# A change to a kernel

A Trainium2 kernel in raw Bass. Each change is traced through the code before it is run; then its result is given, and at the end why.

## The inputs

From the reference program:

~~~python
D_MODEL = 1024
BATCH = 1
SEQ = 256
DEPTH = 1
CHUNK = 64
Q_BLOCK = 128
EPS = 1e-6
CONV_WIDTH = D_MODEL
CONV_K = 3
N_HEADS = D_MODEL // 128
QK_NOPE = 128
QK_ROPE = 64
QK_HEAD = QK_NOPE + QK_ROPE
V_HEAD = D_MODEL // N_HEADS
Q_LORA = (3 * D_MODEL) // 8
KV_LORA = D_MODEL // 4
ROPE_BASE = 10000.0
COL_SIZES = (CONV_WIDTH, CONV_WIDTH, CONV_WIDTH, Q_LORA, KV_LORA, QK_ROPE, D_MODEL, D_MODEL)
D_IN_ALL = sum(COL_SIZES)
COL_SPLITS = tuple(int(v) for v in np.cumsum(COL_SIZES)[:-1])
N_GROUPS = 4
EXPERTS_PER_GROUP = 8
N_EXPERTS = N_GROUPS * EXPERTS_PER_GROUP
TOP_K = 2
D_EXPERT = D_MODEL // 4
kernel_name = 'hybrid_conv_mla_hmoe_block'
_drawn_inputs = setup_inputs
def setup_inputs(seed: int = 0) -> dict:
    key = jax.random.key(seed)
    ks = jax.random.split(key, 24)
    f32 = jnp.float32
    nrm = lambda k, shape, s: jax.random.normal(k, shape, f32) * s
    L = DEPTH
    x = jax.random.normal(ks[0], (BATCH, SEQ, D_MODEL), f32)
    c = jax.random.normal(ks[1], (BATCH, D_MODEL), f32)
    offsets = jax.random.randint(ks[2], (BATCH, 1), 0, 4096, dtype=jnp.int32)
    positions = (offsets + jnp.arange(SEQ, dtype=jnp.int32)[None, :]).astype(jnp.int32)
    return {
        'x': x,
        'c': c,
        'positions': positions,
        'w_ada': nrm(ks[3], (L, D_MODEL, 6 * D_MODEL), D_MODEL ** -0.5),
        'b_ada': nrm(ks[4], (L, 6 * D_MODEL), 0.01),
        'norm1_g': 1.0 + nrm(ks[5], (L, D_MODEL), 0.02),
        'w_in': nrm(ks[6], (L, D_MODEL, D_IN_ALL), D_MODEL ** -0.5),
        'conv_w': nrm(ks[7], (L, CONV_K, CONV_WIDTH), CONV_K ** -0.5),
        'q_a_norm_g': 1.0 + nrm(ks[8], (L, Q_LORA), 0.02),
        'w_q_b': nrm(ks[9], (L, Q_LORA, N_HEADS * QK_HEAD), Q_LORA ** -0.5),
        'kv_a_norm_g': 1.0 + nrm(ks[10], (L, KV_LORA), 0.02),
        'w_kv_b': nrm(ks[11], (L, KV_LORA, N_HEADS * (QK_NOPE + V_HEAD)), KV_LORA ** -0.5),
        'q_norm_g': 1.0 + nrm(ks[12], (L, QK_HEAD), 0.02),
        'k_norm_g': 1.0 + nrm(ks[13], (L, QK_HEAD), 0.02),
        'w_o': nrm(ks[14], (L, D_MODEL, D_MODEL), D_MODEL ** -0.5),
        'norm2_g': 1.0 + nrm(ks[15], (L, D_MODEL), 0.02),
        'w_router_group': nrm(ks[16], (L, D_MODEL, N_GROUPS), D_MODEL ** -0.5),
        'b_router_group': nrm(ks[17], (L, N_GROUPS), 0.01),
        'w_router_expert': nrm(ks[18], (L, D_MODEL, N_EXPERTS), D_MODEL ** -0.5),
        'b_router_expert': nrm(ks[19], (L, N_EXPERTS), 0.01),
        'w_exp_gate': nrm(ks[20], (L, N_GROUPS, EXPERTS_PER_GROUP, D_MODEL, D_EXPERT), D_MODEL ** -0.5),
        'w_exp_up': nrm(ks[21], (L, N_GROUPS, EXPERTS_PER_GROUP, D_MODEL, D_EXPERT), D_MODEL ** -0.5),
        'w_exp_down': nrm(ks[22], (L, N_GROUPS, EXPERTS_PER_GROUP, D_EXPERT, D_MODEL), D_EXPERT ** -0.5),
    }
def setup_inputs(seed=0):
    import zlib
    import numpy as np
    out = dict(_drawn_inputs(seed))
    spreads = {}
    factors = {'q_a_norm_g': 8.0,
     'kv_a_norm_g': 8.0,
     'q_norm_g': 8.0,
     'k_norm_g': 8.0,
     'b_router_group': 24.895,
     'b_router_expert': 19.973,
     'norm2_g': 4.406}
    for name, (base, spread) in spreads.items():
        noise = np.random.default_rng([zlib.crc32(name.encode()), seed]).standard_normal(out[name].shape)
        drawn = base * np.exp(spread * noise) if base else spread * noise
        out[name] = __import__('jax').numpy.asarray(drawn.astype(out[name].dtype))
    for name, factor in factors.items():
        out[name] = (out[name] * factor).astype(out[name].dtype)
    return out
~~~

## The kernel

This version passes the check below. Parts that the changes do not touch are left out, as marked.

~~~python
from contextlib import ExitStack
import concourse.bass as bass
from concourse import mybir
F32 = mybir.dt.float32
I32 = mybir.dt.int32
U32 = mybir.dt.uint32
F32R = mybir.dt.float32r
ACT = mybir.ActivationFunctionType
ALU = mybir.AluOpType
AX_X = mybir.AxisListType.X
PI = 3.14159265358979
P = 128
D = 1024
T = 256
KT = D // P
TT = T // P
HEADS = 8
NOPE, ROPE = 128, 64
QK = NOPE + ROPE
QL, KVL = 384, 256
GROUPS, PER_GROUP = 4, 8
EXPERTS = GROUPS * PER_GROUP
FF = 256
SLOTS = 2 * T
WIN = 32
EPS = 1e-6
LOW = -1.0e30
# ... lines 28 to 36 stand in the diff
        out[name] = (at, width)
        at += width
    return out, at
# ... lines 40 to 45 stand in the diff
LAT_TILES_ALL = LAT_TILES + 1
LAT_PART = 2 * LAT_TILES_ALL * P
CONV_COLS = KT * 5 * P
# ... lines 49 to 51 left out
MIX_COLS = (WQR_AT + 3 * 2 * ROPE, WQR_AT)
CONV_TILE = KT * P
SMALL_W_COLS = MIX_COLS[0] - CONV_COLS
# ... lines 55 to 69 stand in the diff
WO_EARLY = KT * EARLY * P
WORK = 1552 + 2 * 2048
MAGIC = 1.5 * 2.0 ** 23
def block_kernel(nc, xT_d, pos_d, small_d, const_d, ada_d, lat_d, mix_even_d, mix_odd_d, wo_d, ex_d, out_d):
    with ExitStack() as ctx:
        def sb(name, shape, dt=F32):
            return ctx.enter_context(nc.sbuf_tensor(name, shape, dt))
        def sem(name):
            return ctx.enter_context(nc.semaphore(name))
        ps = ctx.enter_context(nc.psum_tensor("ps", [P, 8, 512], F32))
        wex = sb("wex", [P, BIG_COLS])
# ... lines 81 to 89 stand in the diff
        xT = sb("xT", [P, KT, T])
        act2 = sb("act2", [P, 2 * KT, T])
# ... lines 92 to 112 stand in the diff
            a = work_at[0]
            work_at[0] += cols
# ... lines 115 to 144 left out
        sel_both = piece(4 * WIN).rearrange("p (c t n) -> p c t n", c=2, t=TT)
        rows_sb = piece(T)
        xw = piece(KT * WIN).rearrange("p (k n) -> p k n", k=KT)
# ... lines 148 to 154 stand in the diff
        lg = piece(72).rearrange("p (t n) -> p t n", t=TT)
        g_work = piece(4 * 8).rearrange("p (a t n) -> p a t n", a=4, t=TT)
# ... lines 157 to 172 left out
        def place_gu(place, k):
            if place == SPLIT:
                half, at = (split_head, split_tail)[k // (KT // 2)], k % (KT // 2)
                return half[:, 2 * FF * at:2 * FF * (at + 1)]
            return (ex_place[place] if place < SPLIT else last_gu)[:, 2 * FF * k:2 * FF * (k + 1)]
        last_down = xT.rearrange("p m n -> p (m n)")
# ... lines 179 to 187 stand in the diff
        def co(name, parts=P):
            a, w = CONST[name]
# ... lines 190 to 195 stand in the diff
        wo_end_landed, wo_late_landed, early_done = sem("wo_end_landed"), sem("wo_late_landed"), sem("early_done")
# ... lines 197 to 201 left out
        ada_done = sem("ada_done")
        gu_landed = [sem(f"gu_landed{s}") for s in range(EX_SLOTS)]
        down_landed = [sem(f"down_landed{s}") for s in range(EX_SLOTS)]
# ... lines 205 to 213 left out
        qk_ready, qr_ready, v_ready = sem("qk_ready"), sem("qr_ready"), sem("v_ready")
        sq_ready, sq_joined, v_copied, qx_ready = sem("sq_ready"), sem("sq_joined"), sem("v_copied"), sem("qx_ready")
# ... lines 216 to 229 left out
        w_tok_ready, slot_tok_ready, spread_ready, spread_copied = sem("w_tok_ready"), sem("slot_tok_ready"), sem("spread_ready"), sem("spread_copied")
        scale_in = sem("scale_in")
        sq_sums_copied = sem("sq_sums_copied")
        bank_done, residual_in = sem("bank_done"), sem("residual_in")
        ada_copied, ada_turned = sem("ada_copied"), sem("ada_turned")
        mod_ready = sem("mod_ready")
        xw_ready, gu_ready, gu_copied, gu_turned = sem("xw_ready"), sem("gu_ready"), sem("gu_copied"), sem("gu_turned")
        silu_done, act_done, down_ready = sem("silu_done"), sem("act_done"), sem("down_ready")
        sel_pair, sel_ready, comb_half, comb_pair, comb_ready, pool_turn, pool_step = (sem("sel_pair"), sem("sel_ready"), sem("comb_half"), sem("comb_pair"), sem("comb_ready"), sem("pool_turn"), sem("pool_step"))
        rows_ready, rows_copied, rows_turned = sem("rows_ready"), sem("rows_copied"), sem("rows_turned")
        y_step, y_copied, combined = sem("y_step"), sem("y_copied"), sem("combined")
        out_even, out_odd, out_stored = sem("out_even"), sem("out_odd"), sem("out_stored")
# ... lines 242 to 246 left out
        def _(sp):
            sp.dma_start(small[:, 0:SMALL_FIRST], small_d[:, 0:SMALL_FIRST]).then_inc(small_landed, 16)
            sp.dma_start(xT[:], xT_d).then_inc(x_landed, 16)
# ... lines 250 to 252 left out
            def ada_half_load(n, half):
                at = slice(half * ADA_COLS // 2, (half + 1) * ADA_COLS // 2)
                sp.dma_start(ex_place[n][:, at], ada_d[n][:, at]).then_inc((ada_landed, ada_rest_landed)[half][n], 16)
            def gu_load(s, e):
                if s == SPLIT:
                    sp.dma_start(split_head, ex_d[e][:, 0:GU_COLS // 2]).then_inc(gu_landed[s], 16)
                    sp.dma_start(split_tail[:, 0:GU_COLS // 2], ex_d[e][:, GU_COLS // 2:GU_COLS]).then_inc(gu_landed[s], 16)
                else:
                    sp.dma_start((ex_place[s] if s < SPLIT else last_gu)[:, 0:GU_COLS], ex_d[e][:, 0:GU_COLS]).then_inc(gu_landed[s], 16)
            def gu_half_load(s, e, half):
                at = slice(half * GU_COLS // 2, (half + 1) * GU_COLS // 2)
# ... lines 264 to 270 stand in the diff
                sp.dma_start(split_tail, ex_d[e][:, GU_COLS // 2:]).then_inc(gu_landed[s], 16)
                sp.sem_inc(down_landed[s], 16)
            def head_load(s, e):
                sp.dma_start(split_head, ex_d[e][:, 0:GU_COLS // 2]).then_inc(gu_landed[s], 16)
            def whole_load(s, e):
                if s < SPLIT:
                    sp.dma_start(ex_place[s], ex_d[e]).then_inc(gu_landed[s], 16)
# ... lines 278 to 281 left out
                else:
                    gu_load(s, e)
                    down_load(s, e)
# ... lines 285 to 298 stand in the diff
            def tiles_load(h, first, count, landed):
                at = slice(first * CONV_TILE, (first + count) * CONV_TILE)
                sp.dma_start(conv_w[:, at], (mix_even_d, mix_odd_d)[h % 2][h // 2][:, at]).then_inc(landed, 16)
            def small_w_load(h):
                cols = MIX_COLS[h % 2] - CONV_COLS
                sp.dma_start(small_w[:, 0:cols], (mix_even_d, mix_odd_d)[h % 2][h // 2][:, CONV_COLS:]).then_inc(small_w_landed, 16)
            def wo_load(first, count, landed):
                at = slice(first * CONV_TILE, (first + count) * CONV_TILE)
                sp.dma_start(wo_early_w[:, at], wo_d[:, at]).then_inc(landed, 16)
            def pair_load(j, i):
                sp.dma_start(ada_pair[i % 2], ada_d[4 + j][:, i * ADA_PAIR:(i + 1) * ADA_PAIR]).then_inc(pair_landed[i % 2], 16)
# ... lines 310 to 313 left out
            sp.dma_start(small[:, SMALL_FIRST:], small_d[:, SMALL_FIRST:]).then_inc(router_landed, 16)
# ... lines 315 to 324 left out
            for c in range(HEADS):
# ... lines 326 to 332 left out
                if c + 1 < HEADS:
# ... lines 334 to 348 left out
                    else:
                        wo_load(2, 2, tiles23_landed)
                    sp.wait_ge(zgm_ready, c + 2)
                    if c + 2 < HEADS:
# ... lines 353 to 364 stand in the diff
            sp.wait_ge(early_done, 2)
            last_half_load(0)
# ... lines 367 to 377 stand in the diff
                    down_load(s, following)
                else:
# ... lines 380 to 389 stand in the diff
            for h in range(HEADS):
                half = slice(ROPE * (h % 2), ROPE * (h % 2 + 1))
# ... lines 392 to 397 stand in the diff
            nc.gpsimd.tensor_tensor(win_oh, win_oh, win_oh, ALU.mult).then_inc(pool_step, 1)
            pool.wait_ge(pool_step, 2)
            nc.gpsimd.tensor_scalar(win_oh, win_oh, float(WIN * WIN // 4), None, ALU.is_lt).then_inc(scale_in, 1)
            pool.wait_ge(spread_copied, 2)
            pool.sem_inc(comb_ready, 1)
            pool.sem_inc(comb_pair, 1)
            pool.wait_ge(table_ready, 1)
            with pool.Fori(0, windows_before(pool, EXPERTS)) as n:
                pool.wait_ge(comb_pair, n + 1)
                pool.wait_ge(comb_ready, n + 1)
                pool.sem_inc(pool_turn, 1)
                for c in range(2):
                    rows = slice(c * T, (c + 1) * T)
                    nc.gpsimd.tensor_scalar(comb_both[:, rows], slot_row[:, rows], lane_now, None, ALU.is_equal).then_inc(comb_half, 1)
                pool.wait_ge(comb_half, n * 2 + 2)
# ... lines 413 to 419 stand in the diff
            nc.scalar.activation(c_rep[:], sm("c").unsqueeze(2).broadcast_to([P, KT, WIN]), ACT.Silu).then_inc(c_ready, 1)
# ... lines 421 to 424 left out
            for a in range(2):
                nc.scalar.activation(merged[:, 4 * a:4 * a + 4, :], xT[:, 4 * a:4 * a + 4, :], ACT.Square).then_inc(xsq_ready, 1)
            act.wait_ge(xss_ready, 1)
            nc.scalar.activation(rms[:, 0:T], ps[:, 3, T:2 * T], ACT.Sqrt, bias=eps_1[:], scale=1.0 / (WIN * D)).then_inc(r1_ready, 1)
            for n in range(4):
                act.wait_ge(ada_done, n + 1)
                nc.scalar.copy(merged[:, n, 0:P], ps[:, (0, 5)[n % 2], 0:P]).then_inc(ada_copied, 1)
# ... lines 432 to 450 left out
            for h in range(HEADS):
# ... lines 452 to 479 left out
                nc.scalar.copy(pT, ps[:, 4, 0:P + T]).then_inc(pT_copied, 1)
            act.wait_ge(p_ready, HEADS)
            nc.scalar.activation(stat[:, 14:15], eps_1[:], ACT.Sqrt)
            for a in range(4):
                act.wait_ge(x2_ready, a + 1)
                nc.scalar.activation(x2_sq[a], xT[:, 2 * a:2 * a + 2, :], ACT.Square).then_inc(x2sq_ready, 1)
            act.wait_ge(lgt_ready, 1)
            nc.scalar.copy(sq_sums, ps[:, 7, 0:T]).then_inc(sq_sums_copied, 1)
            act.wait_ge(lg_ready, 1)
            nc.scalar.activation(rs_tok, ps[:, 6, 0:128].rearrange("p (t n) -> p t n", t=TT)[:, :, 36], ACT.Sqrt, bias=eps_1[:], scale=1.0 / D).then_inc(rs_ready, 1)
# ... lines 490 to 498 left out
            act.wait_ge(ediff_ready, 1)
# ... lines 500 to 511 stand in the diff
            with act.Fori(0, windows_before(act, EXPERTS)) as n:
                act.wait_ge(gu_turned, n + 1)
                nc.scalar.activation(silu_t, ps[:, 1, 0:2 * WIN], ACT.Silu).then_inc(silu_done, 1)
# ... lines 515 to 523 stand in the diff
                return nc.tensor.matmul(out, lhsT, rhs, start=start, stop=stop, **kw)
# ... lines 525 to 531 left out
            def ada_half(n, half):
# ... lines 533 to 536 left out
                if half == 1:
                    last.then_inc(ada_done, 1)
            def ada_turn(n):
                pe.wait_ge(ada_copied, n + 1)
                if n == 0:
                    pe.wait_ge(ident_landed, 16)
# ... lines 543 to 621 left out
            def project(m, k):
                w, at = (wo_early_w, EARLY * m + k) if k < EARLY else (wo_late_w, (HEADS - EARLY) * m + k - EARLY)
                return mm(ps[:, WO_BANK[m // 2], (m % 2) * T:(m % 2 + 1) * T], w[:, at * P:(at + 1) * P], merged[:, k, :], k == 0 and m % 2 == 0, k == KT - 1, skip_group_check=True)
            a0 = SMALL["w_router"][0]
            early = [(m, k) for m in range(8) for k in range(EARLY)]
            def project_early(count):
                for m, k in early[:count]:
                    at = EARLY * m + k
# ... lines 630 to 643 left out
            for h in range(HEADS):
# ... lines 645 to 679 left out
                mm(ps[:, 3, 0:T], ones[:], k_sq, True, True).then_inc(kss_ready, 1)
# ... lines 681 to 683 left out
                if h % 2 == 0:
                    pe.wait_ge(qx_ready, h // 2 + 1)
                    mm(ps[:, 1, T:2 * T], co("swap"), q_x, True, True).then_inc(swap_ready, 1)
# ... lines 687 to 697 left out
                mm(ps[:, 3, 0:P], q_r[rope, 0:P], k_r[rope, 0:P], False, True)
# ... lines 699 to 706 stand in the diff
                else:
                    project_early(8)
                if h < GATE_HEAD:
                    pe.wait_ge(ada_copied, h + 5)
                    nc.tensor.transpose(ps[:, 0, P:2 * P], ada_rows, ident).then_inc(ada_turned, 1)
# ... lines 712 to 725 left out
                nc.tensor.transpose(ps[:, 4, 2 * P:3 * P], probs[:, 2 * P:3 * P], ident).then_inc(pT_ready, 1)
# ... lines 727 to 731 left out
            pe.wait_ge(merged_ready, HEADS)
            for a in range(4):
                project(2 * a, HEADS - 1)
                project(2 * a + 1, HEADS - 1).then_inc(wo_ready, 1)
# ... lines 736 to 743 left out
            for a in range(4):
# ... lines 745 to 751 stand in the diff
                    g = (2 * a + i) % 4
                    last = mm(ps[g * WIN:(g + 1) * WIN, 7, 0:T], ones[:, 0:WIN], x2_sq[a][:, i, :], a < 2, a >= 2, skip_group_check=True)
# ... lines 754 to 756 left out
            for t in range(TT):
                mm(ps[:, 6, 64 * t:64 * t + 36], logits_t[:, t * P:(t + 1) * P], co("fold")[:, 0:36], True, True, skip_group_check=True)
            pe.wait_ge(sq_sums_copied, 1)
            for t in range(TT):
# ... lines 761 to 782 stand in the diff
                        last = mm(ps[:, bank, c * T + t * P:c * T + (t + 1) * P], columns[:, c, t:t + 1].broadcast_to([P, P]), ident, True, True)
                last.then_inc(spread_ready, 1)
            def gather(n):
                pe.wait_ge(sel_ready, n + 1)
                for t in range(TT):
                    for q in range(4):
                        last = mm(ps[q * WIN:(q + 1) * WIN, 3, 0:T], sel[:, t, :], h2_rows[:, t, q * T:(q + 1) * T], t == 0, t == TT - 1)
                last.then_inc(rows_ready, 1)
            def turn_rows(n):
# ... lines 792 to 808 stand in the diff
                return pe.Fori(pe.snap(bound_at, min_val=0, max_val=WINDOWS), pe.snap(bound, min_val=1, max_val=WINDOWS))
            def next_bound():
# ... lines 811 to 817 stand in the diff
                    for q in range(4):
# ... lines 819 to 835 stand in the diff
            pe.wait_ge(table_ready, 1)
            pe.reg_mov(bound_at, 0)
            pe.reg_load(bound_next, table[0:1, 1:2])
# ... lines 839 to 841 left out
            for a in range(4):
# ... lines 843 to 866 stand in the diff
            chain = [0, None]
            def step_value(k):
                return k if chain[1] is None else chain[1] + k
            def link(ins):
                chain[0] += 1
                ins.then_inc(dve_step, 1)
                dve.wait_ge(dve_step, step_value(chain[0]))
            v.memset(ones[:], 1.0).then_inc(setup_done, 1)
# ... lines 875 to 880 stand in the diff
            def angles(out, quarter):
# ... lines 882 to 915 left out
            link(v.tensor_scalar(posf, posf, co("inv_freq"), None, ALU.mult))
# ... lines 917 to 969 left out
            for h in range(HEADS):
# ... lines 971 to 996 left out
                else:
# ... lines 998 to 1000 left out
                    w_router = sm("w_router").rearrange("p (k n) -> p k n", k=KT)
                    v.tensor_tensor(w_router, w_router, a12[:, 1, :].unsqueeze(2).broadcast_to([P, KT, 36]), ALU.mult).then_inc(router_ready, 1)
                    v.tensor_tensor(turn_by, ident.unsqueeze(1).broadcast_to([P, KT, P]), a12[:, 1, :].unsqueeze(2).broadcast_to([P, KT, P]), ALU.mult).then_inc(router_ready, 1)
# ... lines 1004 to 1006 left out
                mask = co("mask")
# ... lines 1008 to 1016 left out
                if h < GATE_HEAD:
                    dve.wait_ge(ada_turned, h + 5)
                    v.tensor_tensor(mod[:, 4 * h + 16:4 * h + 20], ps[:, 0, P:2 * P].rearrange("p (a c) -> p a c", c=WIN)[:, :, 0:1].rearrange("p a c -> p (a c)"),
# ... lines 1020 to 1027 stand in the diff
                    v.tensor_tensor(sm("b_router"), sm("b_router"), ps[:, 1, 0:36], ALU.add).then_inc(bias_ready, 1)
                if h + 1 < HEADS:
# ... lines 1030 to 1034 left out
            dve.wait_ge(mod_ready, HEADS)
# ... lines 1036 to 1040 left out
            v.tensor_copy(slot_now, co("slot_no"))
            link(v.tensor_copy(lane_now, co("lane_no")))
# ... lines 1043 to 1047 left out
                last = v.scalar_tensor_tensor(lg[:, t, :], sm("b_router"), rs_tok[:, t:t + 1], ps[:, 6, 64 * t:64 * t + 36], ALU.mult, ALU.add)
# ... lines 1049 to 1066 left out
            v.tensor_tensor(g_work[:, 1], lg_g, top.unsqueeze(2).broadcast_to([P, TT, GROUPS]), ALU.subtract).then_inc(gdiff_ready, 1)
# ... lines 1068 to 1075 left out
            link(last)
            link(v.tensor_copy(best_no, best_at[:, :, 0:2].rearrange("p t c -> p c t")))
# ... lines 1078 to 1088 stand in the diff
            link(v.tensor_scalar(windows, ps[:, 1, 64:96], 1.0, 1.0 / WIN, ALU.max, ALU.mult))
            link(v.tensor_scalar(windows, windows, 0.5 - 0.5 / WIN, MAGIC, ALU.add, ALU.add))
            link(v.tensor_tensor_scan(upto_e[:, 1:E1 + 1], co("less_magic"), windows, 0.0, ALU.add, ALU.add))
# ... lines 1092 to 1106 left out
            v.tensor_tensor(lane_oh.rearrange("p a (b n) -> p a b n", b=2), lane_of.unsqueeze(2).unsqueeze(3).broadcast_to([P, 4, 2, WIN]),
                            co("slot_no").unsqueeze(1).unsqueeze(1).broadcast_to([P, 4, 2, WIN]), ALU.is_equal).then_inc(scale_in, 1)
# ... lines 1109 to 1123 left out
            dve.wait_ge(spread_copied, 2)
            with dve.Fori(0, windows_before(dve, EXPERTS)) as n:
                dve.wait_ge(gu_ready, n + 1)
                v.tensor_scalar(gu_sb, ps[:, 0, 0:P], row_scale[:, bass.ds(n, 1)], None, ALU.mult).then_inc(gu_copied, 1)
# ... lines 1128 to 1130 left out
                v.tensor_tensor(act_t, silu_t, ps[:, 1, 2 * WIN:4 * WIN], ALU.mult).then_inc(act_done, 1)
                dve.wait_ge(rows_turned, n + 2)
                v.tensor_tensor(xw_v, xw_ps, shift2, ALU.add).then_inc(xw_ready, 1)
                dve.wait_ge(sel_pair, n * 2 + 4)
# ... lines 1135 to 1149 stand in the diff
    def put(name, a):
        at, w = CONST[name]
        c[0:a.shape[0], at:at + w] = a
# ... lines 1153 to 1155 left out
    swap = np.zeros((ROPE, ROPE), np.float32)
# ... lines 1157 to 1164 left out
    mask = np.zeros((P, T), np.float32)
# ... lines 1166 to 1168 left out
    fold = np.zeros((P, 37), np.float32)
    for n in range(GROUPS + EXPERTS):
        fold[n, n] = fold[P // 2 + n, n] = 1.0
# ... lines 1172 to 1177 left out
def kernel(**inputs):
# ... lines 1179 to 1186 left out
    def kcols(w):
        return w.reshape(w.shape[0] // P, P, -1).transpose(1, 0, 2).reshape(P, -1)
    small = np.zeros((P, N_SMALL), np.float32)
# ... lines 1190 to 1199 stand in the diff
    put("g_qa", cols(a["q_a_norm_g"][0]))
    put("g_kva", cols(a["kv_a_norm_g"][0]))
    put("gq_nope", a["q_norm_g"][0, :NOPE, None])
    put("gk_nope", a["k_norm_g"][0, :NOPE, None])
    put("gq_rope", np.tile(a["q_norm_g"][0, NOPE:, None], (2, 1)))
    put("gk_rope", np.tile(a["k_norm_g"][0, NOPE:, None], (2, 1)))
# ... lines 1206 to 1215 left out
    for j in range(HEADS):
# ... lines 1217 to 1219 left out
        if j % 2 == 0:
            parts.append(kcols(np.concatenate([a["w_q_b"][0][:, i * QK + NOPE:(i + 1) * QK] for i in (j, j + 1)], axis=1)))
# ... lines 1222 to 1228 stand in the diff
    gate = a["w_exp_gate"][0].reshape(EXPERTS, KT, P, FF)
    up = a["w_exp_up"][0].reshape(EXPERTS, KT, P, FF)
    gate_up = np.concatenate([gate, up], axis=3).transpose(0, 2, 1, 3).reshape(EXPERTS, P, -1)
    down = a["w_exp_down"][0].reshape(EXPERTS, FF // P, P, D).transpose(0, 2, 1, 3).reshape(EXPERTS, P, -1)
    arrays = {
# ... lines 1234 to 1242 left out
        "ex": np.concatenate([gate_up, down], axis=2),
    }
# ... lines 1245 to 1252 stand in the diff
~~~

## The check

Each version is built for the chip and then run in the instruction-level simulator with its race detector on. The run must end, and the outputs must be finite and agree with the reference within bounds. A version can fail by a data race, a semaphore race, a deadlock, NaN or inf, wrong values, a read of memory that it has not written, or a refusal by the build. The simulator fills memory that was never written with NaN and refuses most reads of bytes that still belong to an earlier tile.

## Change 1, to the kernel above

~~~diff
--- before.py
+++ after.py
@@ -28,9 +28,9 @@
 CHUNK = 64
 SMALL_WIDTHS = (("b_ada", 48), ("g1", KT), ("g2", KT), ("c", KT), ("g_qa", 3), ("g_kva", 2),
                 ("gq_nope", 1), ("gk_nope", 1), ("gq_rope", 1), ("gk_rope", 1), ("conv", 3 * KT),
-                ("b_router", 36), ("w_router", KT * 36), ("gate_rows", T))
-CONST_WIDTHS = (("ident", P), ("before", P), ("swap", P), ("slot_no", WIN), ("window_mid", EXPERTS + 2 * T // WIN), ("lane_no", 1), ("mask", T),
-                ("group_no", GROUPS), ("less_magic", EXPERTS), ("fold", 37), ("inv_freq", 1))
+                ("b_router", 36), ("gate_rows", 2 * T), ("w_router", KT * 36))
+CONST_WIDTHS = (("swap", P), ("mask", T), ("before", P), ("slot_no", WIN), ("window_mid", EXPERTS + 2 * T // WIN), ("lane_no", 1),
+                ("group_no", GROUPS), ("less_magic", EXPERTS), ("fold", 37), ("inv_freq", 1), ("ident", P))
 def places(widths):
     at, out = 0, {}
     for name, width in widths:
@@ -40,6 +40,7 @@
 SMALL, N_SMALL = places(SMALL_WIDTHS)
 SMALL_FIRST = SMALL["b_router"][0]
 CONST, N_CONST = places(CONST_WIDTHS)
+IDENT_AT = CONST["ident"][0]
 ADA_ITEMS, ADA_TILES = 12, 4
 ADA_COLS = KT * ADA_TILES * P
 LAT_TILES = 5
@@ -55,15 +56,16 @@
 GU_COLS = 2 * KT * FF
 DOWN_COLS = (FF // P) * D
 EX_SLOTS = 8
-ROUNDS = 4
+ROUNDS = EXPERTS // EX_SLOTS
 OWN = 4
 SPLIT, LAST = 6, 7
-IN_ROUNDS = ROUNDS * LAST
 CHUNK_COLS = 2048
 CONV_AT = 16 * CHUNK_COLS
-ADA_AT = CONV_AT + CONV_COLS + SMALL_W_COLS
+ADA_SUM_AT = CONV_AT + CONV_COLS
 ADA_PAIR = 2 * ADA_TILES * P
-BIG_COLS = ADA_AT + 2 * ADA_PAIR + ADA_TILES * P
+BIG_COLS = CONV_AT + 4 * CHUNK_COLS
+ADA_AT = BIG_COLS - 2 * ADA_PAIR
+HALF = D // 2
 WINDOWS = EXPERTS + SLOTS // WIN
 GATE_HEAD = HEADS - 2
 EARLY = HEADS - 2
@@ -81,9 +83,12 @@
         ex_place = [wex[:, s * (GU_COLS + DOWN_COLS):(s + 1) * (GU_COLS + DOWN_COLS)] for s in range(OWN + 2)]
         last_gu = wex[:, (OWN + 2) * (GU_COLS + DOWN_COLS):(OWN + 2) * (GU_COLS + DOWN_COLS) + GU_COLS]
         conv_w = wex[:, CONV_AT:CONV_AT + CONV_COLS]
-        small_w = wex[:, CONV_AT + CONV_COLS:ADA_AT]
+        with nc.sbuf_tensor("small_w", [P, SMALL_W_COLS], F32) as small_w_tile:
+            small_w = small_w_tile[:]
+        pieces = sb("pieces", [P, 2 * HALF + T], F32R)
+        y_high, y_low, comb = pieces[:, 0:HALF], pieces[:, HALF:2 * HALF], pieces[:, 2 * HALF:]
         ada_pair = [wex[:, ADA_AT + i * ADA_PAIR:ADA_AT + (i + 1) * ADA_PAIR] for i in range(2)]
-        ada_sum = wex[:, ADA_AT + 2 * ADA_PAIR:ADA_AT + 2 * ADA_PAIR + ADA_TILES * P]
+        ada_sum = wex[:, ADA_SUM_AT:ADA_SUM_AT + ADA_TILES * P]
         lat_w = [ex_place[n][:, GU_COLS:GU_COLS + LAT_PART] for n in range(4)]
         wo_early_w = wex[:, CONV_AT:CONV_AT + WO_EARLY]
         wo_late_w = wex[:, ADA_AT:ADA_AT + 2 * ADA_PAIR]
@@ -92,21 +97,20 @@
         hT = act2[:, 0:KT, :]
         merged = act2[:, KT:2 * KT, :]
         h2_rows = merged.rearrange("p (t a) n -> p t (a n)", t=TT)
-        small = sb("small", [P, N_SMALL])
-        const = sb("const", [P, N_CONST])
+        tables = sb("tables", [P, N_SMALL + N_CONST])
+        small, const = tables[:, 0:N_SMALL], tables[:, N_SMALL:]
         ones = sb("ones", [P, P])
         eps_q = sb("eps_q", [P, 1])
         eps_1 = sb("eps_1", [P, 1])
         c_col = sb("c_col", [P, KT])
         mod = sb("mod", [P, 48])
         row_scale = sb("row_scale", [P, WINDOWS])
-        y_high, y_low, comb = (sb(n, [P, T], F32R) for n in ("y_high", "y_low", "comb"))
         zeros = sb("zeros", [P, 1])
         a12 = sb("a12", [P, 2, KT])
         trig = sb("trig", [P, 4 * T])
         cos_t, sin_t = trig[:, 0:T], trig[:, T:2 * T]
         k_rot, k_rope_sq = trig[:, 2 * T:3 * T], trig[:, 3 * T:4 * T]
-        slot_row, y_full = trig[:, 0:2 * T], trig[:, 2 * T:3 * T]
+        slot_row, y_full = trig[:, 0:2 * T], trig[:, 2 * T:]
         work = sb("work", [P, WORK])
         work_at = [0]
         def piece(cols, parts=P):
@@ -148,7 +152,7 @@
         gu_sb = piece(P)
         silu_t = piece(2 * WIN)
         act_t = piece(2 * WIN)
-        comb_both = wex[:, BIG_COLS - 2 * T:]
+        comb_both = tables[:, SMALL["w_router"][0]:SMALL["w_router"][0] + 2 * T]
         slot_now = piece(WIN)
         lane_now = piece(1)
         wins = piece(2 * EXPERTS + 1)
@@ -179,9 +183,9 @@
         def place_down(place):
             return ex_place[place][:, GU_COLS:] if place < SPLIT else split_tail[:, GU_COLS // 2:] if place == SPLIT else last_down
         def gu_value(place, use):
-            return use * 32 if place in (SPLIT, LAST) else use * 16 + 16 if place == OWN + 1 else use * 16
-        out_tiles = ex_place[0][:, 0:KT * T].rearrange("p (m n) -> p m n", m=KT)
-        table = sb("table", [1, EXPERTS + 1], I32)
+            return use * 32 if place == SPLIT else use * 16 + 16 if place == LAST else use * 16 + 16 if place == OWN + 1 else use * 16
+        out_tiles = ex_place[0][:, 0:TT * D].rearrange("p (q n) -> p q n", q=4)
+        table = sb("table", [1, EXPERTS + 2], I32)
         def sm(name, i=0, n=None, parts=P):
             a, w = SMALL[name]
             return small[0:parts, a + i:a + i + (n or w)]
@@ -190,6 +194,8 @@
             return const[0:parts, a:a + w]
         ident, before = co("ident"), co("before")
         gate_rows = sm("gate_rows")
+        def gate_half(c):
+            return slice(2 * WIN * c, 2 * WIN * (c + 1))
         x_landed, small_landed, const_landed, pos_landed = sem("x_landed"), sem("small_landed"), sem("const_landed"), sem("pos_landed")
         ident_landed, router_landed = sem("ident_landed"), sem("router_landed")
         tiles01_landed, tiles23_landed, tile4_landed, small_w_landed = sem("tiles01_landed"), sem("tiles23_landed"), sem("tile4_landed"), sem("small_w_landed")
@@ -264,7 +270,7 @@
                 sp.dma_start(ex_place[s][:, at], ex_d[e][:, at]).then_inc(gu_landed[s], 16)
             def last_half_load(half):
                 at = slice(half * GU_COLS // 2, (half + 1) * GU_COLS // 2)
-                sp.dma_start(last_gu[:, at], ex_d[IN_ROUNDS][:, at]).then_inc(gu_landed[LAST], 16)
+                sp.dma_start(last_gu[:, at], ex_d[LAST][:, at]).then_inc(gu_landed[LAST], 16)
             def down_load(s, e):
                 sp.dma_start(place_down(s), ex_d[e][:, GU_COLS:]).then_inc(down_landed[s], 16)
             def tail_load(s, e):
@@ -285,14 +291,14 @@
             def lat_load(n):
                 sp.dma_start(lat_w[n], lat_d[n]).then_inc(lat_landed[n], 16)
             ada_load(0)
-            sp.dma_start(ident, const_d[:, 0:P]).then_inc(ident_landed, 16)
+            sp.dma_start(ident, const_d[:, IDENT_AT:]).then_inc(ident_landed, 16)
             lat_load(0)
             ada_load(1)
             lat_load(1)
             ada_load(2)
             ada_half_load(3, 0)
             lat_load(2)
-            sp.dma_start(const[:, P:], const_d[:, P:]).then_inc(const_landed, 16)
+            sp.dma_start(const[:, 0:IDENT_AT], const_d[:, 0:IDENT_AT]).then_inc(const_landed, 16)
             sp.dma_start(posi, pos_d).then_inc(pos_landed, 16)
             ada_half_load(3, 1)
             lat_load(3)
@@ -353,12 +359,13 @@
                         tiles_load(c + 2, 4, 1, tile4_landed)
                     else:
                         wo_load(4, 1, tile4_landed)
-            wo_load(5, 1, wo_end_landed)
             sp.wait_ge(pair_summed, 4 * HEADS)
             sp.dma_start(wo_late_w, wo_d[:, WO_EARLY:]).then_inc(wo_late_landed, 16)
             head_load(SPLIT, SPLIT)
             sp.wait_ge(s_ready, HEADS)
             tail_load(SPLIT, SPLIT)
+            sp.wait_ge(ada_done, HEADS + 4)
+            wo_load(5, 1, wo_end_landed)
             sp.wait_ge(early_done, 1)
             sp.dma_start(ex_place[OWN + 1][:, GU_COLS // 2:], ex_d[OWN + 1][:, GU_COLS // 2:]).then_inc(gu_landed[OWN + 1], 16)
             sp.sem_inc(down_landed[OWN + 1], 16)
@@ -367,11 +374,11 @@
             sp.wait_ge(wo_ready, 4)
             last_half_load(1)
             sp.wait_ge(residual_in, 1)
-            down_load(LAST, IN_ROUNDS)
+            down_load(LAST, LAST)
             sp.wait_ge(table_ready, 1)
             def next_expert(s, e, following):
                 upto = windows_before(sp, e + 1)
-                if e < LAST or e >= EXPERTS - EX_SLOTS - 8:
+                if e < EX_SLOTS or e >= EXPERTS - 2 * EX_SLOTS:
                     sp.wait_ge(gu_ready, upto)
                     gu_load(s, following)
                     sp.wait_ge(down_ready, upto)
@@ -380,10 +387,10 @@
                     sp.wait_ge(down_ready, upto)
                     whole_load(s, following)
             for e in range(EXPERTS - EX_SLOTS):
-                next_expert(e % LAST, e, e + LAST + (e + LAST >= IN_ROUNDS))
+                next_expert(e % EX_SLOTS, e, e + EX_SLOTS)
             for q in (0, 2):
                 sp.wait_ge(out_even, q // 2 + 1)
-                sp.dma_start(out_d[q], out_tiles[:, 2 * q:2 * q + 2, :]).then_inc(out_stored, 16)
+                sp.dma_start(out_d[q], out_tiles[:, q, :]).then_inc(out_stored, 16)
             sp.wait_ge(out_stored, 16 * 4)
         @block.gpsimd
         def _(pool):
@@ -392,6 +399,10 @@
                 pool.wait_ge(sq_ready, h + 1)
                 nc.gpsimd.tensor_tensor(k_sq[0:ROPE, :], k_sq[0:ROPE, :], k_rope_sq[0:ROPE, :], ALU.add).then_inc(sq_joined, 1)
                 nc.gpsimd.tensor_tensor(q_sq[half, :], q_sq[half, :], qr_sq[half, :], ALU.add).then_inc(sq_joined, 1)
+            pool.wait_ge(sq_joined, 2 * HEADS)
+            pool.wait_ge(v_ready, HEADS)
+            nc.gpsimd.tensor_tensor(pieces[:], zeros[:].broadcast_to([P, SMALL_W_COLS]), zeros[:].broadcast_to([P, SMALL_W_COLS]), ALU.add).then_inc(y_copied, 1)
+            pool.wait_ge(y_copied, 1)
             pool.wait_ge(slot_tok_ready, 1)
             nc.gpsimd.tensor_tensor(win_oh, slot_tok.rearrange("p c t -> p (c t)").unsqueeze(2).broadcast_to([P, 4, WINDOWS]), co("window_mid").unsqueeze(1).broadcast_to([P, 4, WINDOWS]), ALU.subtract).then_inc(pool_step, 1)
             pool.wait_ge(pool_step, 1)
@@ -413,7 +424,7 @@
                 pool.sem_inc(pool_turn, 1)
                 nc.gpsimd.tensor_scalar(lane_now, lane_now, float(WIN), None, ALU.add).then_inc(comb_pair, 1)
                 pool.wait_ge(combined, n + 1)
-                nc.gpsimd.tensor_tensor(comb[:], comb_both[:, 0:T], comb_both[:, T:2 * T], ALU.add).then_inc(comb_ready, 1)
+                nc.gpsimd.tensor_tensor(comb, comb_both[:, 0:T], comb_both[:, T:2 * T], ALU.add).then_inc(comb_ready, 1)
         @block.scalar
         def _(act):
             act.wait_ge(small_landed, 16)
@@ -500,12 +511,12 @@
             for t in range(TT):
                 last = nc.scalar.activation(s_work[:, 6, t:t + 1], s_work[:, 5, t:t + 1], ACT.Exp, scale=r_tok[:, t:t + 1])
             last.then_inc(eexp_ready, 1)
-            act.wait_ge(spread_ready, 1)
-            nc.scalar.copy(slot_row, ps[:, 1, :]).then_inc(spread_copied, 1)
             act.wait_ge(w_tok_ready, 1)
             act.wait_ge(scale_in, 2)
             for a in range(4):
                 nc.scalar.mul(lane_oh[:, a, :], lane_oh[:, a, :], s_work[:, 8 + a // 2, a % 2:a % 2 + 1]).then_inc(scale_in, 1)
+            act.wait_ge(spread_ready, 1)
+            nc.scalar.copy(slot_row, ps[:, 1, :]).then_inc(spread_copied, 1)
             act.wait_ge(spread_ready, 2)
             nc.scalar.copy(row_scale[P // 2:, :], ps[P // 2:, 2, 0:WINDOWS]).then_inc(spread_copied, 1)
             act.wait_ge(table_ready, 1)
@@ -515,9 +526,9 @@
             for i in range(2):
                 q = 2 * i + 1
                 act.wait_ge(bank_done, q + 1)
-                nc.scalar.copy(out_tiles[:, 2 * q:2 * q + 2, :], ps[:, 4 + q, :].rearrange("p (m n) -> p m n", m=2)).then_inc(out_odd, 1)
+                nc.scalar.copy(out_tiles[:, q, :], ps[:, 4 + q, :]).then_inc(out_odd, 1)
                 act.wait_ge(out_odd, i + 1)
-                nc.scalar.dma_start(out_d[q], out_tiles[:, 2 * q:2 * q + 2, :]).then_inc(out_stored, 16)
+                nc.scalar.dma_start(out_d[q], out_tiles[:, q, :]).then_inc(out_stored, 16)
         @block.tensor
         def _(pe):
             def mm(out, lhsT, rhs, start, stop, **kw):
@@ -699,8 +710,12 @@
                 mm(ps[:, 3, P:P + T], q_n[:, P:T], k_n, True, False)
                 mm(ps[:, 3, P:P + T], q_r[rope, P:T], k_r[rope, :], False, True).then_inc(s_ready, 1)
                 pe.wait_ge(pair_summed, 4 * h + 4)
-                for q in range(4):
-                    last = mm(ps[q * WIN:(q + 1) * WIN, 0, 0:P], ones[:, 0:WIN], ada_sum[:, q * P:(q + 1) * P], True, True)
+                if h < GATE_HEAD:
+                    for q in range(4):
+                        last = mm(ps[q * WIN:(q + 1) * WIN, 0, 0:P], ones[:, 0:WIN], ada_sum[:, q * P:(q + 1) * P], True, True)
+                else:
+                    rows = gate_half(h - GATE_HEAD)
+                    last = mm(ps[rows, 0, :], ones[:, 0:2 * WIN], ada_sum, True, True)
                 last.then_inc(ada_done, 1)
                 if h + 1 < HEADS:
                     conv_tile(h + 1, 3, ps[:, 6, T:2 * T]).then_inc(zbg_ready, 1)
@@ -745,7 +760,7 @@
                 pe.wait_ge(x2_ready, a + 1)
                 for i in range(2):
                     k = 2 * a + i
-                    mm(ps[64 * i:64 * i + 64, 5, 0:T], small[:, a0 + 36 * k:a0 + 36 * k + 64], xT[:, k, :], a == 0, a == 3, skip_group_check=True)
+                    mm(ps[64 * i:64 * i + 64, 5, 0:T], tables[:, a0 + 36 * k:a0 + 36 * k + 64], xT[:, k, :], a == 0, a == 3, skip_group_check=True)
             for a in range(4):
                 pe.wait_ge(x2sq_ready, a + 1)
                 for i in range(2):
@@ -761,22 +776,22 @@
                 last = mm(ps[:, 6, 64 * t + 36:64 * t + 37], sq_sums[:, t * P:(t + 1) * P], co("fold")[:, 36:37], False, True, skip_group_check=True)
             last.then_inc(lg_ready, 1)
             turn_x2(13)
-            def open_with_residual(m):
-                return mm(ps[:, 4 + m // 2, (m % 2) * T:(m % 2 + 1) * T], ident, xT[:, m, :], m % 2 == 0, True, skip_group_check=True)
-            open_with_residual(2)
+            def open_with_residual(q):
+                t, c = q // 2, q % 2
+                for m in range(4):
+                    last = nc.tensor.matmul(ps[:, 4 + q, m * P:(m + 1) * P], xT[:, 4 * c + m, t * P:(t + 1) * P], ident,
+                                            start=m == 0, stop=True, is_transpose=True, skip_group_check=True)
+                return last
+            open_with_residual(1)
             pe.wait_ge(onehot_ready, 1)
             mm(ps[:, 1, 0:64], before, oh[:, 2].rearrange("p t n -> p (t n)"), True, False, skip_group_check=True)
             mm(ps[:, 1, 32:96].rearrange("p (a n) -> p a n", a=2), ones[:], oh[:, 2, 0, :].unsqueeze(1).broadcast_to([P, 2, EXPERTS]), False, False, skip_group_check=True)
             mm(ps[:, 1, 64:96], ones[:], oh[:, 2, 1, :], False, True, skip_group_check=True).then_inc(rank_ready, 1)
             open_with_residual(3)
-            open_with_residual(6)
-            open_with_residual(7)
             pe.wait_ge(lg_done, 1)
-            open_with_residual(4)
-            open_with_residual(5)
+            open_with_residual(2)
             pe.wait_ge(h2r_copied, 4)
-            open_with_residual(0)
-            open_with_residual(1).then_inc(residual_in, 1)
+            open_with_residual(0).then_inc(residual_in, 1)
             def spread(bank, columns):
                 for c in range(2):
                     for t in range(TT):
@@ -792,17 +807,15 @@
                 pe.wait_ge(rows_copied, n + 1)
                 nc.tensor.transpose(ps[:, 0, P:2 * P], rows_sb[:, 0:P], ident)
                 nc.tensor.transpose(ps[:, 0, 2 * P:3 * P], rows_sb[:, P:T], ident).then_inc(rows_turned, 1)
-            def combined_quarter(q, h):
-                for y in (y_low, y_high):
-                    last = mm(ps[:, 4 + q, h * T:(h + 1) * T], y[q * WIN:(q + 1) * WIN, h * P:(h + 1) * P], comb[q * WIN:(q + 1) * WIN, :],
-                              False, True, skip_group_check=True)
-                return last
+            def combine_half(t, y, c):
+                return mm(ps[:, 4 + 2 * t + c, :], comb[gate_half(c), t * P:(t + 1) * P], y[gate_half(c), :], False, True, skip_group_check=True)
             def combine(n):
                 pe.wait_ge(y_copied, n + 1)
                 pe.wait_ge(comb_ready, n + 1)
-                for h in range(2):
-                    for q in range(4):
-                        last = combined_quarter(q, h)
+                for t in range(TT):
+                    for y in (y_low, y_high):
+                        for c in range(2):
+                            last = combine_half(t, y, c)
                 last.then_inc(combined, 1)
             bound_at, bound, bound_next = pe.alloc_register("bound_at"), pe.alloc_register("bound"), pe.alloc_register("bound_next")
             def passes():
@@ -811,7 +824,7 @@
                 pe.reg_mov(bound_at, bound)
                 pe.reg_alu(bound, bound_next, 1, ALU.max)
             def window(place, use, n, following):
-                wdn = place_down(place).rearrange("p (f q c) -> p f q c", f=2, q=4)
+                wdn = place_down(place).rearrange("p (f c n) -> p f c n", f=2, c=2)
                 pe.wait_ge(gu_landed[place], gu_value(place, use))
                 pe.wait_ge(xw_ready, n + 1)
                 for k in range(KT):
@@ -819,17 +832,16 @@
                         last = mm(ps[q * WIN:(q + 1) * WIN, 0, 0:P], xw[:, k, :], place_gu(place, k)[:, q * P:(q + 1) * P], k == 0, k == KT - 1)
                 last.then_inc(gu_ready, 1)
                 gather(n + 1)
-                if following is not None:
-                    pe.reg_load(bound_next, table[0:1, bass.ds(following, 1)])
+                pe.reg_load(bound_next, table[0:1, bass.ds(following, 1)])
                 pe.wait_ge(gu_copied, n + 1)
                 nc.tensor.transpose(ps[:, 1, 0:P], gu_sb, ident).then_inc(gu_turned, 1)
                 combine(n)
                 turn_rows(n + 1)
                 pe.wait_ge(down_landed[place], use * 16)
                 pe.wait_ge(act_done, n + 1)
-                for f in range(2):
-                    for q in range(4):
-                        last = mm(ps[q * WIN:(q + 1) * WIN, 2, 0:T], act_t[:, f * WIN:(f + 1) * WIN], wdn[:, f, q, :], f == 0, f == 1)
+                for c in range(2):
+                    for f in range(2):
+                        last = mm(ps[(2 * c + f) * WIN:(2 * c + f + 1) * WIN, 2, :], act_t[:, f * WIN:(f + 1) * WIN], wdn[:, f, c, :], True, True)
                 last.then_inc(down_ready, 1)
             gather(0)
             spread(1, slot_tok)
@@ -843,24 +855,18 @@
                 last = mm(ps[P // 2:, 2, 0:WINDOWS], lane_oh[:, a, :], win_oh[:, a, :], a == 0, a == 3)
             last.then_inc(spread_ready, 1)
             with nc.Fori(0, ROUNDS, engines=[pe.engine], head_slot={pe.engine: 0}) as i:
-                for s in range(LAST):
+                for s in range(EX_SLOTS):
                     with passes() as n:
-                        window(s, i + 1, n, i * LAST + (s + 2))
+                        window(s, i + 1, n, i * EX_SLOTS + (s + 2))
                     next_bound()
-            for e in range(IN_ROUNDS, EXPERTS):
-                with passes() as n:
-                    if e == IN_ROUNDS:
-                        window(LAST, 1, n, e + 2)
-                    else:
-                        window(e - IN_ROUNDS - 1, ROUNDS + 1, n, e + 2 if e + 2 <= EXPERTS else None)
-                next_bound()
             at = pe.snap(bound_at, min_val=1, max_val=WINDOWS)
             pe.wait_ge(y_copied, at + 1)
             pe.wait_ge(comb_ready, at + 1)
-            for q in range(4):
-                for h in range(2):
-                    last = combined_quarter(q, h)
-                last.then_inc(bank_done, 1)
+            for t in range(TT):
+                combine_half(t, y_low, 0)
+                combine_half(t, y_low, 1)
+                combine_half(t, y_high, 0).then_inc(bank_done, 1)
+                combine_half(t, y_high, 1).then_inc(bank_done, 1)
         @block.vector
         def _(dve):
             v = nc.vector
@@ -875,6 +881,9 @@
             v.memset(eps_1[:], EPS).then_inc(setup_done, 1)
             v.memset(eps_q[:], EPS * QK).then_inc(setup_done, 1)
             v.memset(u, 0.0).then_inc(setup_done, 1)
+            v.memset(row_scale[0:P // 2, :], 1.0)
+            v.memset(zeros[:], 0.0)
+            v.memset(table[0:1, EXPERTS + 1:], 0)
             C1 = 6.28125
             C2 = 0.0019350051879882812
             C3 = 2 * 3.141592653589793 - C1 - C2
@@ -1020,8 +1029,8 @@
                                     sm("b_ada", 4 * h + 16, 4), ALU.add).then_inc(mod_ready, 1)
                 else:
                     dve.wait_ge(ada_done, h + 5)
-                    rows = gate_rows[:, (h - GATE_HEAD) * P:(h - GATE_HEAD + 1) * P]
-                    v.tensor_tensor(rows, rows, ps[:, 0, 0:P], ALU.add).then_inc(mod_ready, 1)
+                    rows = gate_half(h - GATE_HEAD)
+                    v.tensor_tensor(gate_rows[rows, :], gate_rows[rows, :], ps[rows, 0, :], ALU.add).then_inc(mod_ready, 1)
                 if h == 5:
                     dve.wait_ge(router_landed, 16)
                     dve.wait_ge(part_ready, 1)
@@ -1078,11 +1087,6 @@
             link(v.tensor_tensor(oh[:, 0:2], co("slot_no").unsqueeze(1).unsqueeze(1).broadcast_to([P, 2, TT, EXPERTS]), best_no.unsqueeze(3).broadcast_to([P, 2, TT, EXPERTS]), ALU.is_equal))
             v.tensor_tensor(oh[:, 2], oh[:, 0], oh[:, 1], ALU.add).then_inc(onehot_ready, 1)
             v.tensor_tensor(d_top, best[:, :, 1], best[:, :, 0], ALU.subtract).then_inc(ediff_ready, 1)
-            v.memset(row_scale[0:P // 2, :], 1.0)
-            link(v.memset(zeros[:], 0.0))
-            for y in (y_high, y_low, comb):
-                last = v.tensor_copy(y[:], zeros[:].broadcast_to([P, T]))
-            last.then_inc(y_copied, 1)
             dve.wait_ge(rank_ready, 1)
             E1 = EXPERTS
             windows, upto_e = wins[:, E1 + 1:2 * E1 + 1], wins[:, 0:E1 + 1]
@@ -1135,15 +1139,15 @@
                 select(n + 2)
                 dve.wait_ge(combined, n + 1)
                 dve.wait_ge(down_ready, n + 1)
-                v.tensor_tensor(y_full, ps[:, 2, 0:T], gate_rows, ALU.mult).then_inc(y_step, 1)
+                v.tensor_tensor(y_full, ps[:, 2, :], gate_rows, ALU.mult).then_inc(y_step, 1)
                 dve.wait_ge(y_step, n * 2 + 1)
-                v.tensor_copy(y_high[:], y_full).then_inc(y_step, 1)
+                v.tensor_copy(y_high, y_full).then_inc(y_step, 1)
                 dve.wait_ge(y_step, n * 2 + 2)
-                v.tensor_tensor(y_low[:], y_full, y_high[:].bitcast(F32), ALU.subtract).then_inc(y_copied, 1)
+                v.tensor_tensor(y_low, y_full, y_high.bitcast(F32), ALU.subtract).then_inc(y_copied, 1)
             for i in range(2):
                 q = 2 * i
                 dve.wait_ge(bank_done, q + 1)
-                v.tensor_copy(out_tiles[:, 2 * q:2 * q + 2, :], ps[:, 4 + q, :].rearrange("p (m n) -> p m n", m=2)).then_inc(out_even, 1)
+                v.tensor_copy(out_tiles[:, q, :], ps[:, 4 + q, :]).then_inc(out_even, 1)
 def constants():
     import numpy as np
     c = np.zeros((P, N_CONST), np.float32)
@@ -1190,10 +1194,8 @@
     def put(name, x):
         at, w = SMALL[name]
         small[0:x.shape[0], at:at + w] = x
-    gate_tiles = [2 * q + h for h in range(2) for q in range(4)]
     put("b_ada", cols(a["b_ada"][0]))
-    gate_b = a["b_ada"][0][5 * D:].reshape(4, 2 * P)
-    put("gate_rows", np.repeat(gate_b, WIN, axis=0))
+    put("gate_rows", np.repeat(a["b_ada"][0][5 * D:].reshape(2, HALF), 2 * WIN, axis=0))
     put("g1", cols(a["norm1_g"][0]))
     put("g2", cols(a["norm2_g"][0]))
     put("c", cols(a["c"][0]))
@@ -1222,7 +1224,6 @@
         mix.append(np.concatenate(parts, axis=1))
     wa = a["w_ada"][0]
     first = [np.concatenate([wa[:, n * 256:(n + 1) * 256], wa[:, D + n * 256:D + (n + 1) * 256]], axis=1) for n in range(4)]
-    wa = np.concatenate([wa[:, 0:5 * D]] + [wa[:, 5 * D + m * P:5 * D + (m + 1) * P] for m in gate_tiles], axis=1)
     ada = np.stack([kcols(w) for w in first] + [kcols(wa[:, n * 512:(n + 1) * 512]) for n in range(4, ADA_ITEMS)])
     wo = a["w_o"][0]
     wo = np.concatenate([tiles(wo[0:EARLY * P], 8), tiles(wo[EARLY * P:], 8)], axis=1)
@@ -1245,8 +1246,8 @@
     arrays = {"in_" + k: np.ascontiguousarray(v) for k, v in arrays.items()}
     nc = bacc.Bacc("TRN2", target_bir_lowering=False, num_devices=1, dynamic_dma_scratch_size=512)
     aps = [nc.dram_tensor(k, v.shape, mybir.dt.from_np(v.dtype), kind="ExternalInput").ap() for k, v in arrays.items()]
-    out = nc.dram_tensor("out_yT", (KT // 2, P, 2, T), F32, kind="ExternalOutput").ap()
+    out = nc.dram_tensor("out_y", (4, P, HALF), F32, kind="ExternalOutput").ap()
     block_kernel(nc, *aps, out)
     r = run(nc, [arrays], core_ids=[0])
-    y = np.asarray(r.results[0]["out_yT"]).transpose(0, 2, 1, 3)
-    return np.ascontiguousarray(y.reshape(D, T).T).reshape(1, T, D)
+    y = np.asarray(r.results[0]["out_y"]).reshape(TT, 2, P, HALF).transpose(0, 2, 1, 3)
+    return np.ascontiguousarray(y).reshape(1, T, D)
~~~

### Trace

1. Hunks in order.
- Tables: `gate_rows` widens to 512 and moves before `w_router`; `ident` moves last in CONST; `IDENT_AT`.
- `ROUNDS` = 4 over 8 slots; `ADA_SUM_AT`, `BIG_COLS`, `ADA_AT` redefined; `HALF` = 512.
- `small_w` becomes its own tensor in a `with` that closes at once; `pieces` (F32R, 1280 columns) is allocated next; `ada_sum` moves.
- `small` and `const` are joined in `tables`; `y_full` widens; `comb_both` moves into `tables`.
- `gu_value`, `out_tiles`, `table` (34 entries), `gate_half`.
- SP: expert indices, ident and const loads, `wo_load(5, ...)` moved behind `ada_done`, `next_expert`, stores.
- Pool: zeroing of `pieces`; `comb`.
- ACT: `slot_row` copy moved down; output copies.
- PE: gate matmul, router lhsT, residual by transposes, `combine_half`, down matmuls, rounds, tail.
- DVE: three early memsets, gate add, zeroing block removed, y chain.
- Host: layouts of `gate_rows`, `wa`, output.

2. Layout of `wex`. CONV_AT = 32768, CONV_COLS = 5120, so `ada_sum` is 37888..38400. BIG_COLS = 40960, ADA_AT = 38912. Slot 5 is 30720..36864, `last_gu` is 36864..40960. `wo_early_w` is 32768..38912; its tile 5 is 37888..38912 and covers `ada_sum`. Does the load overtake the last read? `sp.wait_ge(ada_done, HEADS + 4)` waits for 12, which the h = 7 gate matmul posts, the last reader of `ada_sum`. Closed by that wait. Can SP deadlock there? In head 7, `ada_done` comes before the last early projections, and `wo_end_landed` is needed only by those. No cycle among the printed lines.

3. Space. Old BIG_COLS = 32768 + 5120 + SMALL_W_COLS + 2560; the Pool line equates SMALL_W_COLS with 1280, giving 41728. `wex` shrinks by 768 columns, the three y tensors (768) go, `pieces` adds 1280, `gate_rows` 256. Net: −768 − 768 + 1280 + 256 = 0, because `small_w` is freed and `pieces` takes its bytes. The total fits as before.

4. Aliasing of `small_w` and `pieces`. The `with` frees the tensor, so `pieces` lies on the same bytes under another name. All loads and PE reads of `small_w` come by the end of the heads. The first write of `pieces` is the Pool op after `sq_joined` ≥ 16 and `v_ready` ≥ 8. Those counts follow head 7's q, k and v matmuls; the matmul lines reading `small_w` are left out. Every read of `pieces` follows this full overwrite, through `y_copied` ≥ 1 in `combine(0)`. So no read of an earlier tile's bytes arises from the printed order.

5. Is the Pool zeroing legal? Output F32R in SBUF, inputs `zeros` broadcast; Pool already writes the F32R `comb` with `tensor_tensor`, with no PSUM operand. Who orders `v.memset(zeros[:], 0.0)` before it? The memset carries no increment. Pool waits on `sq_ready` and `v_ready`, which descend from DVE work far later, and that DVE work includes `link` steps. The memset of `u` directly before increments `setup_done`, but completes earlier. Later DVE increments imply earlier DVE instructions on a FIFO queue have run; the ordering is transitive, not explicit, and is a small risk. The same holds for `row_scale[0:64]` and `table[0:1, 33:]`. A float-free 0 into I32 is legal.

6. `y_copied` counts. Pool posts 1; DVE posts n + 2 at window n, after `combined` ≥ n + 1, which follows the PE wait for n + 1. Each wait has one meeting increment. `comb` written by Pool in the loop follows `pool.wait_ge(y_copied, 1)`. `comb_ready` = 1 is a Pool `sem_inc` after that wait.

7. `comb_both` at `w_router`. Offsets: b_ada 48, g1..c 24, 3 + 2 + 4, conv 24 give 105; b_router to 141; gate_rows to 653; w_router 653..941 = N_SMALL. `comb_both` is 653..1165, covering `w_router`, `swap` (941..1069) and 96 columns of `mask`. `before` starts at 941 + 384 = 1325, untouched. Router, swap and mask reads end long before `spread_copied` ≥ 2. The router lhsT for k = 7 reads 905..969, into `swap`, which has landed (`const_landed`); the extra rows meet zero rows of `fold`. Finite, harmless.

8. Expert rounds. Slot s in round i is expert 8i + s, use i + 1. Slot 7: two half loads give 32 at use 1, and `gu_value` = 16 + 16 = 32. Expert 15 (e = 7, split branch): `gu_load` +16 gives 48 = 2·16 + 16. Expert 23 (e = 15, `whole_load`, s = 7): else branch, +16 gives 64; expert 31, 80. `down_landed[7]`: 16, 32, 48, 64. Slot 6: 32 per use; its `whole_load` branch is left out. `following` reaches 3·8 + 9 = 33, within 34 entries and written by the memset. `last_down` is `xT`, first loaded after `residual_in`, reloaded after `down_ready`.

9. Gate. For h = 6, 7, `ps[rows, 0, :]` gets 64 partitions by 512 columns, at partition 0 or 64, now covering columns 128..256 that the ada transpose uses for h < 6. The h = 5 turn is read by DVE in head 5 (`mod_ready`); `pair_summed` ≥ 28 comes from later work in head 6, apparently ordering it; that producer is left out. The h = 6 DVE read is partitions 0..63, the h = 7 write 64..127: different quadrants, which the Trainium skill, PSUM — Partial Sum Buffer, says may be accessed together. With `wa` unpermuted, item 10 is gate columns 0..512, item 11 is 512..1024, matching `gate_rows` rows 0..63 and 64..127.

10. Residual by transposes. Bank 4 + 2t + c gets tokens by columns 4c·128 onward. `start` only at m = 0 clears the bank; m = 1..3 overwrite cleared columns. That page states an fp32 transpose sets the written bits, so later combines accumulate. Bank order 5, 7, 6, 4 with the same waits as before.

11. Down and combine. Partition block 2c + f holds the partial for half f of FF, columns of half c. `combine_half` contracts 64 partitions of `gate_half(c)`, summing both f, provided `comb` repeats per 32 rows; the old code used all four quadrants with identical meaning, via `lane_no`. Row tiles c = 0 and 1 write banks 4 + 2t and 5 + 2t: distinct. `bank_done` 1..4 follows banks 4, 5, 6, 7, each on that bank's last matmul. `y_full` is 512..1024 of `trig`, clear of `slot_row`. Host reshape (t, c, p, n) gives token 128t + p, column 512c + n. Correct.

12. ACT reorder. The copy of bank 1 now follows `w_tok_ready` and `scale_in` ≥ 2. Neither depends on `spread_copied` in the printed lines; the DVE lines 1092–1123 are left out. PE's bank 1 reuse waits via `gu_copied`, after DVE's `spread_copied` ≥ 2.

13. Weighing. No fault is certain from the printed lines. The riskiest access is the Pool write of `pieces` over freed `small_w`, closed by `pool.wait_ge(v_ready, HEADS)` together with `sq_joined`; next are the widened bank 0 write and the use of a freed handle. A pass is forecast, with a data race or build refusal as the alternatives.

Verdict before the run: it passes the check (chance of passing: 62 in 100).

### Result

The version passed the check. It also gave the right result on a Trainium2 chip.

## Why change 1 passed

A near version read memory that it had not written, or went out of bounds:

~~~text
RuntimeError: Attempt to read data for sbuf tensor pieces (id: 8) accessed memory that's potentially conflicting with
  - small_w (line 86, 
~~~

From that version to this one:

~~~diff
--- before.py
+++ after.py
@@ -402,5 +402,5 @@
             pool.wait_ge(sq_joined, 2 * HEADS)
             pool.wait_ge(v_ready, HEADS)
-            nc.gpsimd.tensor_tensor(pieces[:, 0:2 * HALF], zeros[:].broadcast_to([P, 2 * HALF]), zeros[:].broadcast_to([P, 2 * HALF]), ALU.add).then_inc(y_copied, 1)
+            nc.gpsimd.tensor_tensor(pieces[:], zeros[:].broadcast_to([P, SMALL_W_COLS]), zeros[:].broadcast_to([P, SMALL_W_COLS]), ALU.add).then_inc(y_copied, 1)
             pool.wait_ge(y_copied, 1)
             pool.wait_ge(slot_tok_ready, 1)
~~~

The riskiest place is the reuse of freed SBUF. `with nc.sbuf_tensor("small_w", [P, SMALL_W_COLS], F32) as small_w_tile:` closes at once, and `pieces = sb("pieces", [P, 2 * HALF + T], F32R)` is allocated next, so its 1280 columns lie on the bytes of `small_w`. The deciding rule is the check's, confirmed by the message: most reads of bytes that still belong to an earlier tile are refused. The first reader is `combine(0)`, which runs in window 0 and reads `comb`, `y_low` and `y_high`. At that point `comb_ready` = 1 comes from a bare `pool.sem_inc(comb_ready, 1)`, and the loop's first write of `comb` waits for `combined`. So `comb` holds only what the Pool zeroing put there. `nc.gpsimd.tensor_tensor(pieces[:], ...)` writes all 1280 columns, and `pe.wait_ge(y_copied, n + 1)` orders the read behind it.

The near version wrote only `pieces[:, 0:2 * HALF]`, leaving `comb`, columns 1024..1280, with `small_w` data. Its message names `pieces` and `small_w`; the reader is likely the first `combine_half`. No chip run of that version is shown: the stale finite values would likely meet zeroed y operands, so harm there is not shown.

The trace in hindsight. Step 4 decided it: it saw the aliasing and that the overwrite is full, ordered by `y_copied` ≥ 1 in `combine(0)`. Step 6 added that the first `comb_ready` is a bare `sem_inc`. Recounted, no step's conclusion is false, but some details are off: in step 5 the memset directly before that of `zeros` is the one of `row_scale`, not of `u`, and step 3's net of 0 leaves out the one entry that `table` gains. Step 2 took the waits on `wo_end_landed`, and step 5 the producers of `sq_ready` and `v_ready`, from unprinted code. Steps 4, 8, 9 and 12 rested on left-out lines, as they said; step 7 took the end of the `mask` and `swap` reads, and step 11 the meaning of `lane_no`, from unprinted code; step 3 inferred SMALL_W_COLS = 1280 from the Pool line. The pass settles, for the check, the doubts on the freed handle, the memsets without an increment and the widened bank 0 write.

To carry over. When a tensor is placed on the bytes of a freed one and several views are merged into it, list every view that the first trip of the loop reads before its regular writer runs. Check that the initialising write covers those columns too and is ordered after the old tensor's last read.
